# A change to a kernel

A Trainium2 kernel in raw Bass. Each change is traced through the code before it is run; then its result is given, and at the end why.

## The inputs

From the reference program:

~~~python
D_MODEL = 1024
BATCH = 1
SEQ = 256
DEPTH = 1
HEAD_DIM = 64
A_HEADS = 8
B_HEADS = 8
IDX_HEADS = 8
IDX_DIM = 64
DILATED_PATTERNS = ((128, 1), (512, 4), (2048, 16))
TOPK_MAX = 256
D_A = A_HEADS * HEAD_DIM
D_B = B_HEADS * HEAD_DIM
D_FF = ((8 * D_MODEL + 767) // 768) * 256
ROPE_THETA = 10000.0
RMS_EPS = 1e-6
BLOCK = 128
ATTN_SCALE = HEAD_DIM ** -0.5
IDX_SCALE = (IDX_DIM ** -0.5) * (IDX_HEADS ** -0.5)
IN_SPLITS = (D_A, D_A, D_A, D_B, HEAD_DIM, HEAD_DIM, IDX_HEADS * IDX_DIM, IDX_DIM, IDX_HEADS, D_MODEL, D_MODEL)
IN_OFFSETS = tuple(int(o) for o in np.cumsum(IN_SPLITS)[:-1])
D_IN = int(sum(IN_SPLITS))
MIX_WIDTH = D_MODEL
N_HEADS = (MIX_WIDTH // 2) // HEAD_DIM
N_KV_HEADS = 2
ATTN_WIDTH = N_HEADS * HEAD_DIM
KV_WIDTH = N_KV_HEADS * HEAD_DIM
CONV_CH = MIX_WIDTH - ATTN_WIDTH
CONV_GROUPS = CONV_CH // HEAD_DIM
CONV_W = 31
IN_WIDTH = ATTN_WIDTH + 2 * KV_WIDTH + 2 * CONV_CH
Q_BLOCK = 128
GRID_W = 64
ROPE_AXIS_DIM = HEAD_DIM // 2
def setup_inputs(seed=0):
    out = dict(first_inputs(seed))
    for name, value in second_inputs(seed + 1).items():
        if name != "x":
            out[name + "_2"] = value
    return out
def setup_inputs(seed=0):
    import zlib
    import numpy as np
    out = dict(_drawn_inputs(seed))
    spreads = {}
    factors = {'norm1_g_2': 3.384,
     'q_norm_g_2': 8.0,
     'k_norm_g_2': 8.0,
     'conv_b_2': 15.24,
     'conv_ln_g_2': 13.416,
     'conv_ln_b_2': 24.819,
     'norm2_g_2': 10.3,
     'final_g_2': 8.218}
    for name, (base, spread) in spreads.items():
        noise = np.random.default_rng([zlib.crc32(name.encode()), seed]).standard_normal(out[name].shape)
        drawn = base * np.exp(spread * noise) if base else spread * noise
        out[name] = __import__('jax').numpy.asarray(drawn.astype(out[name].dtype))
    for name, factor in factors.items():
        out[name] = (out[name] * factor).astype(out[name].dtype)
    return out
~~~

## The kernel

This version passes the check below. Parts that the changes do not touch are left out, as marked.

~~~python
from contextlib import ExitStack
import numpy as np
import concourse.bass as bass
from concourse import mybir
F32 = mybir.dt.float32
F32R = mybir.dt.float32r
U32 = mybir.dt.uint32
ALU = mybir.AluOpType
ACT = mybir.ActivationFunctionType
AX_X = mybir.AxisListType.X
P = 128
T = 256
TT = T // P
D = 1024
KD = D // P
HD = 64
NH = 8
FF = 2816
KF = FF // P
TOPK = 64
TAPS = 31
PAD = (TAPS - 1) // 2
POOL_TAPS = 17
PE_TAPS = 28
FIRST_TAPS = (1, 3)
TAP_BANK = (2, 0)
NKEY = 128
# ... lines 28 to 31 left out
ETOP = 16
NGATE = 2 * KD
CC = 4
EPS = 1e-6
NNORM = 6
TURNED = (0, 1, 3, 4)
SCALE = HD ** -0.5
# ... lines 39 to 43 left out
RING = 3
# ... lines 45 to 58 left out
    i, first = int(i), n - int(i)
# ... lines 60 to 72 left out
BRIDGE = {0: (0, 4, 4), 1: (8, 0, 5), 2: (18, 9, 2), 3: (8, 7, 5), "up": 5, "mean": 10, "branch": 8}
SMALL = 3 * HD + NH
C_ID, C_COS, C_SIN, C_ACOS, C_ASIN = 0, 128, 256, 384, 512
C_MEAN, C_IOTA, C_LOGC, C_CAUSAL = 640, 768, 784, 784 + 512
NCONST = 784 + 1024
G_NORM, G_QK, G_TAP, G_CONV, G_KEYS = 0, 32, 160, 160 + CC * TAPS, 160 + CC * TAPS + 3 * CC
NPARAM = G_KEYS + 2 * NKEY
# ... lines 80 to 82 left out
    half = HD // 2
# ... lines 84 to 91 left out
        row, col = (pos // 64).astype(np.float32)[:, None] * afreq, (pos % 64).astype(np.float32)[:, None] * afreq
# ... lines 93 to 108 left out
class Psum:
    POOLS = {"D": (0, 1, 2), "S": (3, 4), "T": (5, 6)}
    def __init__(self, banks, filled, emptied):
        self.banks, self.filled, self.emptied = banks, filled, emptied
        self.at, self.order, self.uses, self.turn = {}, [], [0] * 8, dict.fromkeys(self.POOLS, 0)
        self.started = 0
    def plan(self, pool, name, bank=None):
        if bank is None:
            bank = self.POOLS[pool][self.turn[pool] % len(self.POOLS[pool])]
            self.turn[pool] += 1
        self.at[name] = (bank, self.uses[bank])
        self.order.append(name)
        self.uses[bank] += 1
    def bank(self, name):
        return self.banks[self.at[name][0]]
    def start(self, pe, name, freed=None):
        assert self.order[self.started] == name, (self.order[self.started], name)
        self.started += 1
        b, n = self.at[name]
        if freed:
            pe.wait_ge(*freed)
        elif n:
            pe.wait_ge(self.emptied[b], n)
        return self.banks[b]
    def fill(self, ins, name):
        ins.then_inc(self.filled[self.at[name][0]], 1)
    def full(self, eng, name):
        b, n = self.at[name]
        eng.wait_ge(self.filled[b], n + 1)
        return self.banks[b]
    def empty(self, ins, name):
        ins.then_inc(self.emptied[self.at[name][0]], 1)
    def copied(self, eng, name):
        b, n = self.at[name]
        eng.wait_ge(self.emptied[b], n + 1)
# ... lines 144 to 154 left out
def halves_in_order(name):
    halves = [(t, half) for t in range(TT) for half in range(2)]
    return halves if name in (None, "down") else sorted(halves, key=lambda x: x[1])
def nkeys(kind, t):
    return TT if kind == "G" else t + 1
# ... lines 160 to 169 stand in the diff
                ps.plan("S", ("scores",) + units(kind)[s])
            if gate_beside(kind, s) is not None:
                ps.plan("D", ("gate", gate_beside(kind, s)))
# ... lines 173 to 203 left out
    attention("B")
    for c in range(KD):
# ... lines 206 to 213 stand in the diff
    for t in range(TT):
# ... lines 215 to 221 stand in the diff
        ps.plan(None, ("kv2", t), bank=3 + t)
    for t in range(TT):
        ps.plan(None, ("q2", t), bank=t)
# ... lines 225 to 243 left out
        for half in range(2):
            ps.plan(None, ("mix", t, half), bank=(0, 1, 2, 5)[t * 2 + half])
def kernel_body(nc, x_in, stream, consts_in, params_in, norm_final, norm2_g, final_g,
                           peer_u, peer_v, out):
    with ExitStack() as ctx:
        def sb(name, shape, dt=F32):
            return ctx.enter_context(nc.sbuf_tensor(name, shape, dt))
        def sem(name):
            return ctx.enter_context(nc.semaphore(name))
        slab = sb("slab", [P, SLAB])
        base = slab_base(nc, slab)
        def at(name, col, shape, dt=F32):
            assert col + int(np.prod(shape[1:])) <= SLAB, name
            return nc.alloc_sbuf_tensor_at(name, shape, dt, offset=base + 4 * col)
# ... lines 258 to 263 left out
        qT = {n: at(f"qT_{n}", q0 + i * D, [P, 4, T]) for i, n in enumerate(("qi", "qb", "qa", "ka"))}
        qT["q2"] = qT["qi"]
        kT = at("kT", q0 + 4 * D, [P, 2, T])
# ... lines 267 to 272 stand in the diff
        conv_in = at("conv_in", m0, [P, CC, T + 2 * PAD])
        conv_a = at("conv_a", m0 + 1144, [P, CC, T])
        conv_b = at("conv_b", m0 + 1144 + D, [P, CC, T])
# ... lines 276 to 289 left out
        X = at("residual", x0, [P, TT, D])
# ... lines 291 to 296 left out
        hn = at("hn", x0 + 8 * D, [P, TT, D])
        w0 = x0 + 10 * D
        S_sb = at("S_sb", w0, [P, 2, 512])
# ... lines 300 to 302 left out
        relu = at("relu", w0 + 3 * D, [P, 2, 512])
# ... lines 304 to 312 left out
        full = at("full", w0 + 5 * D + 512, [P, 4, 512])
        consts = sb("consts", [P, NCONST])
        params = sb("params", [P, NPARAM])
        gain2 = sb("gain2", [P, D])
# ... lines 317 to 319 left out
        sumsq = sb("sumsq", [P, 2, 2 * NNORM])
        var = sb("var", [P, 2 * NNORM])
        root = sb("root", [P, 2 * NNORM])
        rstd = sb("rstd", [P, 2 * NNORM])
        little = sb("little", [P, 24])
# ... lines 325 to 331 left out
        head_var = sb("head_var", [P, 2, NH])
        head_root = sb("head_root", [P, 2, NH])
# ... lines 334 to 346 left out
        gelu = sb("gelu", [P, ETOP])
# ... lines 348 to 353 stand in the diff
        def table(at, t, n=HD):
# ... lines 355 to 357 left out
        banks = []
        for b in range(6):
            banks.append(ctx.enter_context(nc.psum_tensor(f"bank{b}", [P, 512], F32)))
# ... lines 361 to 366 stand in the diff
        x_in_done = [sem(f"x_in{t}") for t in range(TT)]
# ... lines 368 to 377 left out
        normed = sem("normed")
# ... lines 379 to 389 left out
        ht_full = sem("ht_full")
# ... lines 391 to 397 left out
        head_sq_done = sem("head_sq_done")
        head_var_done = sem("head_var_done")
        head_root_done = sem("head_root_done")
# ... lines 401 to 406 stand in the diff
        lnorm_done = sem("lnorm_done")
        pool_step = sem("pool_step")
        tap_diag_done = sem("tap_diag_done")
        gained = sem("gained")
# ... lines 411 to 446 left out
        def _(sp):
            def load(n):
# ... lines 449 to 453 left out
                sp.dma_start(raw[r][:, :].rearrange("p (g n) -> p g n", g=2),
                             stream[first:first + 2, :, half * D:(half + 1) * D].rearrange("g p n -> p g n")).then_inc(weight_in[r], 16)
# ... lines 456 to 470 left out
            for t in range(TT):
                for half in range(2):
                    cols = slice(half * 512, (half + 1) * 512)
                    sp.wait_ge(fout_done, 2 * t + half + 1)
                    sp.dma_start(out[t * P:(t + 1) * P, cols], X[:, t, cols]).then_inc(out_done, 16)
            sp.wait_ge(out_done, 2 * 16 * TT)
        @block.tensor
        def _(pe):
# ... lines 479 to 484 left out
            def high_part(name):
                pe.wait_ge(high_done, GRANULES.index(name) + 1)
            def low_part(name):
                n = GRANULES.index(name)
                if n < NGRAN - LATE:
                    pe.wait_ge(split_done, n + 1)
                else:
                    pe.wait_ge(late_split_done, n - (NGRAN - LATE) + 1)
# ... lines 493 to 505 left out
            yT = (yT_hi, yT_lo)
# ... lines 507 to 510 left out
            def normed_turn(i):
                begin, between, end = BRIDGE[i]
                keep_warm(begin)
                for half in range(2):
                    for t in range(TT):
                        if half == 0 and t == 1:
                            keep_warm(between)
                        pe.wait_ge(normed, 2 * TT * i + 2 * t + half + 1)
                        name = ("norm", i, t, half)
                        bank = ps.start(pe, name)
                        for c in range(4):
                            k = 4 * half + c
# ... lines 523 to 528 stand in the diff
                def wait(half):
                    for t in range(TT):
# ... lines 531 to 555 stand in the diff
                        for t in range(TT):
# ... lines 557 to 566 stand in the diff
                n = GRANULES.index(gname)
                ws = [[w[n % RING][:, 0:KD * width].rearrange("p (k n) -> p k n", k=KD)[:, k] for k in range(KD)] for w in (w_hi, w_lo)]
                done = by_parts(gname, ws, source, range(KD), [bank[:, 0:width] for bank in opened], True, True)
# ... lines 570 to 584 left out
            def turn(source, name, n):
# ... lines 586 to 686 left out
            for c in range(KD):
                w = granule(f"up{c // 2}", KD)
                bank = ps.start(pe, ("up", c))
                for i in range(2):
                    part = [x[:, 4 * i:4 * i + 4, :] for x in w]
                    ins = channels(bank, i, part, (c % 2) * P, yT, range(4 * i, 4 * i + 4), 4 * i)
                ps.fill(ins, ("up", c))
# ... lines 694 to 712 stand in the diff
                                      cut(w, everything, i, slice(half * 512, (half + 1) * 512)), k == 0, k == KF - 1)
                        if j == KF // 2 - 1:
# ... lines 715 to 723 stand in the diff
                pair(f"conv{c}", ("conv", c))
            pe.wait_ge(rotated_done, 12)
            turn(lambda c: rotated[:, 0, c % 2, (c // 2) * P:(c // 2 + 1) * P], ("turn", "k2"), 4)
# ... lines 727 to 733 left out
            for c in range(CC):
                if c % 2 == 0:
# ... lines 736 to 749 stand in the diff
                ps.start(pe, ("out2", t, 0))
            half_sum(0)
# ... lines 752 to 808 left out
            for half in range(2):
                cols = slice(half * 512, (half + 1) * 512)
# ... lines 811 to 816 left out
        def _(act):
            activation = nc.scalar.activation
            steps = [0]
            def settle(ins):
                steps[0] += 1
                ins.then_inc(act_step, 1)
                act.wait_ge(act_step, steps[0])
# ... lines 824 to 827 left out
            def column(buf, n):
                return buf[:, n:n + 1]
            def square(source, t, half, n):
                settle(activation(full[:, 2 * t + half, :], source, ACT.Square, accum_out=sumsq[:, half, n:n + 1]))
            def first_part(n):
                settle(activation(column(var, n), sumsq[:, 0, n:n + 1], ACT.Copy, scale=1.0 / D, bias=EPS))
# ... lines 834 to 846 stand in the diff
                        ps.copied(act, (name, t, half))
                    n = TT * i + t
                    square(X[:, t, half * 512:(half + 1) * 512], t, half, n)
                    if half == 0:
                        first_part(n)
                        continue
                    root_of_sums(n)
                if i == 0:
# ... lines 855 to 879 stand in the diff
                    n = prepared[0]
# ... lines 881 to 885 left out
            def high_of_norm(i, halves=range(2)):
                for half in halves:
                    for t in range(TT):
                        piece = 2 * half + t
                        act.wait_ge(ht_full, 4 * i + piece + 1)
                        activation(hT_hi[:, 4 * half:4 * half + 4, t * P:(t + 1) * P],
                                   ps.bank(("norm", i, t, half))[:, :].rearrange("p (c t) -> p c t", c=4), ACT.Copy).then_inc(ht_high, 1)
# ... lines 893 to 904 left out
            def attention(kind, index, base):
                todo = units(kind)
                for s in range(len(todo) + 1):
                    if s < len(todo):
                        _, t, j = todo[s]
# ... lines 910 to 937 left out
            def sigmoid_of_gates(half):
# ... lines 939 to 941 left out
                activation(part, part, ACT.Sigmoid).then_inc(gate_done, 1)
# ... lines 943 to 971 left out
            for c in range(KD):
                act.wait_ge(merged_sum, c + 1)
                activation(merged_hi[:, c, :], ps.bank(("up", c))[:, 0:T], ACT.Copy).then_inc(merged_high, 1)
# ... lines 975 to 990 stand in the diff
                prepare(f"ffu{j}")
                if j:
                    high_of_ff(j - 1)
# ... lines 994 to 1003 stand in the diff
            for n in range(2 * TT):
                t = n % TT
                name, cols = (("kv2", t), 2 * HD) if n < TT else (("q2", t), NH * HD)
                prepare("kv" if n < TT else "q21")
# ... lines 1008 to 1017 stand in the diff
            prepare("conv3", RING)
            name = ("turn", "k2")
# ... lines 1020 to 1023 left out
            for half in range(2):
                act.wait_ge(center_done, half + 1)
                pair = slice(2 * half, 2 * half + 2)
                activation(conv_b[:, pair, :], conv_a[:, pair, :], ACT.Square).then_inc(square_done, 1)
            warm(ACT.Sqrt)
            act.wait_ge(lvar_done, 1)
            activation(rstd_c[:, 1, :], rstd_c[:, 0, :], ACT.Sqrt).then_inc(lroot_done, 1)
            warm(ACT.Silu)
            for half in range(2):
                act.wait_ge(lnorm_done, half + 1)
                for c in range(2 * half, 2 * half + 2):
                    ins = activation(conv_b[:, c, :], conv_a[:, c, :], ACT.Silu,
                                     bias=params[:, G_CONV + 2 * CC + c:G_CONV + 2 * CC + c + 1],
                                     scale=params[:, G_CONV + CC + c:G_CONV + CC + c + 1])
                settle(ins)
                activation(yT_hi[:, 4 + 2 * half:6 + 2 * half, :], conv_b[:, 2 * half:2 * half + 2, :], ACT.Copy).then_inc(conv_high, 1)
            act.dma_start(gain2[:, :], norm2_g).then_inc(gain2_done, 16)
# ... lines 1041 to 1098 left out
        def _(dve):
# ... lines 1100 to 1103 left out
            def settle(ins):
                steps[0] += 1
                ins.then_inc(dve_step, 1)
                if in_loop[0]:
                    dve.wait_ge(dve_step, loop_step)
                    dve.reg_add(loop_step, loop_step, 1)
                else:
                    dve.wait_ge(dve_step, steps[0])
            def column(buf, n):
                return buf[:, n:n + 1]
            def row(ap, n, width):
                return ap.unsqueeze(1).broadcast_to([P, n, width])
            def each(ap, n, width):
                return ap.unsqueeze(2).broadcast_to([P, n, width])
            def norm_scale(n, done):
                dve.wait_ge(root_done, done)
                settle(v.reciprocal(column(rstd, n), column(root, n)))
            def scaled_tokens(t, source, n):
                for half in range(2):
                    cols = slice(half * 512, (half + 1) * 512)
                    v.tensor_scalar(xs[:, t, cols], source[:, t, cols], column(rstd, n), None, ALU.mult).then_inc(normed, 1)
            def norm(i):
                for t in range(TT):
                    n = TT * TURNED[i] + t
                    norm_scale(n, n + 1)
                    scaled_tokens(t, X, n)
                if i == 0:
                    dve.wait_ge(consts_done, 16)
                turned_norm(i)
            def turned_norm(i):
                for half in range(2):
                    for t in range(TT):
                        bank = ps.full(dve, ("norm", i, t, half))
                        at = G_NORM + 8 * i + 4 * half
                        turned = bank[:, :].rearrange("p (c t) -> p c t", c=4)
                        v.tensor_tensor(turned, turned, each(params[:, at:at + 4], 4, P), ALU.mult).then_inc(ht_full, 1)
                    for t in range(TT):
                        low_of_norm(i, half, t)
            def low_of_norm(i, half, t):
                name = ("norm", i, t, half)
                where = (slice(None), slice(4 * half, 4 * half + 4), slice(t * P, (t + 1) * P))
# ... lines 1145 to 1152 stand in the diff
                    if then:
                        ps.copied(dve, (name, t, half))
                        then(t, slice(half * 512, (half + 1) * 512))
# ... lines 1156 to 1176 left out
            v.memset(little[:, 9:10], 1.0).then_inc(one_done, 1)
# ... lines 1178 to 1310 left out
            def normalise(kind, index, t):
# ... lines 1312 to 1317 left out
                v.tensor_tensor(y_tok[:, :].rearrange("p (h n) -> p h n", h=NH), y_bank[:, :].rearrange("p (h n) -> p h n", h=NH),
                                each(rden[:, index, t, :], NH, HD), ALU.mult).then_inc(y_emptied, 1)
# ... lines 1320 to 1325 left out
            for c in range(KD):
# ... lines 1327 to 1332 left out
                v.tensor_tensor(bank[:, 0:T], bank[:, 0:T], other, ALU.add).then_inc(merged_sum, 1)
# ... lines 1334 to 1346 stand in the diff
                part = full[:, j % 4, :]
                ps.empty(v.tensor_tensor(part, part, bank[:, :], ALU.mult), ("ffu", j))
                ps.copied(dve, ("ffu", j))
# ... lines 1350 to 1366 stand in the diff
                ins = v.tensor_scalar(X[:, t, :], hn[:, t, :], column(rstd, TT * 2 + t), None, ALU.mult)
            settle(ins)
            def head_norm(n, bank, heads):
                b = n % 2
                dve.wait_ge(head_sq_done, n + 1)
                settle(v.tensor_reduce(head_ss[:, b, 0:heads], relu[:, b, 0:heads * HD].rearrange("p (h w) -> p h w", w=HD), AX_X, ALU.add))
                v.tensor_scalar(head_var[:, b, 0:heads], head_ss[:, b, 0:heads], 1.0 / HD, EPS, ALU.mult, ALU.add).then_inc(head_var_done, 1)
                dve.wait_ge(head_root_done, n + 1)
# ... lines 1375 to 1379 left out
            def axial(t, heads, w, a, b):
# ... lines 1381 to 1385 left out
                    sine = turn_tab[:, t, 2 * w + 1, :].rearrange("p (g s w) -> p g s w", g=2, s=2)[:, g]
                    ins = v.tensor_tensor(five(b), five(z)[:, :, ::-1, :], sine.unsqueeze(1).broadcast_to([P, heads, 2, HD // 4]), ALU.mult)
# ... lines 1388 to 1398 stand in the diff
            conv_taps(8)
# ... lines 1400 to 1406 stand in the diff
                a, b = tmp[:, 1, 0:P], tmp[:, 1, P:2 * P]
                axial(t, 2, 1, a, b)
                pair = lambda ap: ap.rearrange("p (h w) -> p h w", h=2).unsqueeze(2).broadcast_to([P, 2, 2, HD])
                v.tensor_tensor(rotated[:, 0, t, 0:2 * P].rearrange("p (h s w) -> p h s w", h=2, s=2), pair(a), pair(b),
                                ALU.add).then_inc(rotated_done, 1)
# ... lines 1412 to 1414 left out
            for t in range(TT):
# ... lines 1416 to 1420 left out
                v.tensor_tensor(rotated[:, 1, t, :], rotated[:, 1, t, :], tmp[:, 1, :], ALU.add).then_inc(rotated_done, 1)
# ... lines 1422 to 1427 stand in the diff
            bank = ps.full(dve, ("mean",))
# ... lines 1429 to 1438 left out
            ps.empty(v.tensor_scalar(rstd_c[:, 0, :], bank[:, 0:T], EPS, None, ALU.add), ("var",))
# ... lines 1440 to 1443 left out
            for half in range(2):
                pair = conv_a[:, 2 * half:2 * half + 2, :]
                v.tensor_tensor(pair, pair, row(rstd_c[:, 0, :], 2, T), ALU.mult).then_inc(lnorm_done, 1)
# ... lines 1447 to 1589 left out
        def _(pool):
            def low_part(n, r):
                pool.wait_ge(high_done, n + 1)
                step = GRAIN // POOL_CUTS
                for i in range(POOL_CUTS):
                    cols = slice(i * step, (i + 1) * step)
                    ins = nc.gpsimd.tensor_tensor(w_lo[r][:, cols], raw[r][:, cols], w_hi[r][:, cols].bitcast(F32), ALU.subtract)
                ins.then_inc(split_done, 1)
# ... lines 1598 to 1607 left out
            done = 0
            for tap in range(TAPS - POOL_TAPS, TAPS):
                first = tap == TAPS - POOL_TAPS
                if not first:
                    pool.wait_ge(pool_step, done)
# ... lines 1613 to 1615 left out
                if not first:
                    pool.wait_ge(pool_step, done)
                    nc.gpsimd.tensor_tensor(conv_p[:, :], conv_p[:, :], conv_m[:, :], ALU.add).then_inc(pool_step, 1)
                    done += 1
            low_parts(before, NGRAN - LATE - 2)
            pool.wait_ge(gain2_done, 16)
            for t in range(TT):
                pool.wait_ge(normed, 2 * TT * len(TURNED) - 2 * TT + 2 * t + 2)
                nc.gpsimd.tensor_tensor(hn[:, t, :], xs[:, t, :], gain2[:, :], ALU.mult).then_inc(hn_done, 1)
            for n in range(NGRAN - LATE - 2, NGRAN - LATE):
                low_part(n, n % RING)
            u_count = pool.alloc_register("u_count")
            v_count = pool.alloc_register("v_count")
            def gather(table_in, rows, arrived, b, m, last=None):
                for i in range(2):
                    nc.gpsimd.indirect_dma_start(
                        rows[2 * m + i][:, :], None, table_in,
                        bass.IndirectOffsetOnAxis(ap=expert[:, b, 2 * m + i:2 * m + i + 1], axis=0)).then_inc(arrived[m] if i == 0 or last is None else last, 16)
# ... lines 1634 to 1681 left out
def kernel(**inputs):
# ... lines 1683 to 1689 left out
    granules = {}
# ... lines 1691 to 1701 left out
    down = chunked(a["w_down"][0])
# ... lines 1703 to 1705 left out
        both = [w_in2[:, at + c * P:at + (c + 1) * P] for at in (768, 1280)]
        granules[f"conv{c}"] = _blocks(np.concatenate(both, 1), T)[0]
    stream = np.stack([granules[n] for n in GRANULES])
    cols = lambda x: x.reshape(-1, P).T
    params = np.concatenate(
        [cols(a["norm_mix"]), cols(a["norm_ffn"]), cols(a["norm1_g_2"]), cols(a["norm2_g_2"]),
         np.broadcast_to(a["q_norm_g_2"], (P, HD)), np.broadcast_to(a["k_norm_g_2"], (P, HD)),
         a["conv_dw_2"][:, 0, :].T.reshape(CC, P, TAPS).transpose(1, 0, 2).reshape(P, CC * TAPS),
         cols(a["conv_b_2"]), cols(a["conv_ln_g_2"]), cols(a["conv_ln_b_2"]),
         a["peer_keys_2"].transpose(2, 0, 1).reshape(P, 2 * NKEY)], 1)
# ... lines 1716 to 1721 left out
    for name, x in arrays.items():
        sent[f"{name}_dram"] = np.ascontiguousarray(x)
        args.append(nc.dram_tensor(f"{name}_dram", x.shape, mybir.dt.from_np(x.dtype), kind="ExternalInput").ap())
    args.append(nc.dram_tensor("out_dram", (T, D), F32, kind="ExternalOutput").ap())
# ... lines 1726 to 1728 left out
~~~

## The check

Each version is built for the chip and then run in the instruction-level simulator with its race detector on. The run must end, and the outputs must be finite and agree with the reference within bounds. A version can fail by a data race, a semaphore race, a deadlock, NaN or inf, wrong values, a read of memory that it has not written, or a refusal by the build. The simulator fills memory that was never written with NaN and refuses most reads of bytes that still belong to an earlier tile. The race detector takes semaphore waits and drains, with what follows from them, as order. Queue order serves between TensorE's matmuls and transposes, except in the row-tile case below; on another engine it does not order a compute instruction's write after an earlier compute instruction's read, whatever the distance. It also counts as data races, when nothing orders them, two engines on one PSUM bank and 32-partition quadrant, reads included; two matmuls from different row tiles of one tiling mode into one bank and quadrant; and two Pool instructions in which different Q7 cores both read or both write the same 16 partitions, the cores being counted from each operand's start partition. A wait on an engine's compute instruction covers its earlier compute instructions. Most reads of SBUF or PSUM bytes last written under another tensor's name are refused, padding included.

## Change 1, to the kernel above

~~~diff
--- before.py
+++ after.py
@@ -160,10 +160,10 @@
 def scored_after(h):
     return {0: [0], 1: []}.get(h, [h - 1]) + ([h] if h == NH - 1 else [])
 def plan_psum(ps):
-    def norm(i):
+    def norm(i, banks=None):
         for half in range(2):
             for t in range(TT):
-                ps.plan("ST"[half], ("norm", i, t, half))
+                ps.plan("ST"[half], ("norm", i, t, half), bank=banks[2 * half + t] if banks else None)
     def attention(kind):
         for s in range(len(units(kind)) + 2):
             if s < 8:
@@ -206,8 +206,9 @@
         ps.plan("D", ("up", c))
     for half in range(2):
         for t in range(TT):
-            ps.plan("D", ("out", t, half))
-    norm(1)
+            ps.plan(None, ("out", t, half), bank=2 * half + t)
+    norm(1, (5, 6, 4, 0))
+    ps.turn["D"] = 1
     for j in range(KF // 2):
         ps.plan("D", ("ffg", j))
         ps.plan("D", ("ffu", j))
@@ -215,7 +216,7 @@
         for half in range(2):
             n = t * 2 + half
             ps.plan(None, ("down", t, half), bank=(0, 1, 2, 3)[n])
-    norm(2)
+    norm(2, (4, 5, 6, 2))
     for c in range(2):
         ps.plan(None, ("conv", c), bank=c)
     for t in range(TT):
@@ -267,6 +268,7 @@
         va = at("va", q0 + 4 * D + 512, [P, TT, 512])
         r0 = q0 + 4 * D + 512 + D
         rotated = at("rotated", r0, [P, 2, TT, 512])
+        root_home = at("root_home", r0, [P, 3 * T])
         yT_lo = at("yT_lo", r0, [P, KD, T], F32R)
         vb = at("vb", r0 + 2048, [P, TT, HD])
         v2 = at("v2", r0 + 2048 + 128, [P, TT, 2 * HD])
@@ -348,6 +350,8 @@
         mixw = sb("mixw", [P, ETOP])
         ident = consts[:, C_ID:C_ID + P]
         mean_w = consts[:, C_MEAN:C_MEAN + P]
+        root_diag, root_rows, gain_cols = root_home[:, 0:T], root_home[:, T:2 * T], root_home[:, 2 * T:2 * T + KD]
+        head_scale = little[:, 22:24]
         iota = consts[:, C_IOTA:C_IOTA + 16]
         final_gain = consts[:, C_LOGC:C_LOGC + D]
         keysT = params[:, G_KEYS:G_KEYS + 2 * NKEY].rearrange("p (w n) -> p w n", w=2)
@@ -361,6 +365,7 @@
         hn_tile = ctx.enter_context(nc.psum_tensor("bank6_7", [P, 1024], F32))
         banks += [hn_tile[:, 0:512], hn_tile[:, 512:1024]]
         y_bank = banks[7]
+        spread = banks[7][:, 0:T]
         ps = Psum(banks, filled, emptied)
         plan_psum(ps)
         weight_in = [sem(f"weight_in{r}") for r in range(RING)]
@@ -401,6 +406,11 @@
         conv_sig = sem("conv_sig")
         conv_done = sem("conv_done")
         center_done = sem("center_done")
+        root_diag_done = sem("root_diagonal_done")
+        spread_done = sem("root_spread_done")
+        ff_scaled = sem("gate_scaled")
+        conv_scaled = sem("conv_scaled")
+        columns_done = sem("norm_final_columns_in")
         square_done = sem("square_done")
         lvar_done = sem("lvar_done")
         lroot_done = sem("lroot_done")
@@ -523,6 +533,21 @@
                             ins = nc.tensor.transpose(bank[:, c * P:(c + 1) * P], xs[:, t, k * P:(k + 1) * P], ident)
                         ps.fill(ins, name)
                 keep_warm(end, banks[0] if i == 3 else y_bank)
+            def raw_turn(i, name, half):
+                for t in range(TT):
+                    ps.copied(pe, (name, t, half))
+                    norm_name = ("norm", i, t, half)
+                    bank = ps.start(pe, norm_name)
+                    for c in range(4):
+                        k = 4 * half + c
+                        ins = nc.tensor.transpose(bank[:, c * P:(c + 1) * P], X[:, t, k * P:(k + 1) * P], ident)
+                    ps.fill(ins, norm_name)
+            def spread_roots(n):
+                pe.wait_ge(root_diag_done, n)
+                for t in range(TT):
+                    cols = slice(t * P, (t + 1) * P)
+                    ins = mm(spread[:, cols], mean_w, root_diag[:, cols], start=True, stop=True)
+                ins.then_inc(spread_done, 1)
             def halves_of(fresh):
                 if fresh is None:
                     return [range(KD)]
@@ -531,25 +556,32 @@
                         ps.copied(pe, ("norm", fresh, t, half))
                     return range(4 * half, 4 * half + 4)
                 return (wait(half) for half in range(2))
-            def by_parts(name, ws, source, chunks, outs, first, last):
-                high_part(name)
-                for t, out_ap in enumerate(outs):
+            def by_parts(name, ws, source, chunks, outs, first, last, between=None):
+                def high_products(t):
                     for k, w in zip(chunks, ws[0]):
                         for x in source:
-                            mm(out_ap, x[:, k, t * P:(t + 1) * P], w, start=first and k == chunks[0] and x is source[0], stop=False)
+                            mm(outs[t], x[:, k, t * P:(t + 1) * P], w, start=first and k == chunks[0] and x is source[0], stop=False)
+                def low_products(t):
+                    for k, w in zip(chunks, ws[1]):
+                        ins = mm(outs[t], source[0][:, k, t * P:(t + 1) * P], w, start=False, stop=last and k == chunks[-1])
+                    return ins
+                high_part(name)
+                high_products(0)
+                if between:
+                    low_part(name)
+                    done = [low_products(0)]
+                    between(done[0])
+                    high_products(1)
+                    return done + [low_products(1)]
+                high_products(1)
                 low_part(name)
-                done = []
-                for t, out_ap in enumerate(outs):
-                    for k, w in zip(chunks, ws[1]):
-                        ins = mm(out_ap, source[0][:, k, t * P:(t + 1) * P], w, start=False, stop=last and k == chunks[-1])
-                    done.append(ins)
-                return done
-            def wide(name, source, banks_of, half, first, last):
+                return [low_products(0), low_products(1)]
+            def wide(name, source, banks_of, half, first, last, between=None):
                 n = GRANULES.index(name)
                 ws = [[w[n % RING][:, :].rearrange("p (g k n) -> p k g n", g=2, k=4)[:, k] for k in range(4)] for w in (w_hi, w_lo)]
                 outs = [bank[:, :].rearrange("p (g n) -> p g n", g=2) for bank in banks_of]
-                return by_parts(name, ws, source, range(4 * half, 4 * half + 4), outs, first, last)
-            def tokens(name, granules, source, tail=(), fresh=None, parts=None):
+                return by_parts(name, ws, source, range(4 * half, 4 * half + 4), outs, first, last, between)
+            def tokens(name, granules, source, tail=(), fresh=None, parts=None, between=None):
                 opened = [ps.start(pe, (name, t) + tail) for t in range(TT)]
                 for half, gname in enumerate(granules):
                     if fresh is not None:
@@ -557,10 +589,10 @@
                             ps.copied(pe, ("norm", fresh, t, half))
                     if parts:
                         parts(half)
-                    done = wide(gname, source, opened, half, half == 0, half == 1)
+                    done = wide(gname, source, opened, half, half == 0, half == 1, between if half else None)
                     if half == 0:
                         partly_read(gname, done[1])
-                for t in range(TT):
+                for t in range(1 if between else 0, TT):
                     ps.fill(done[t], (name, t) + tail)
             def narrow(name, gname, source, width):
                 opened = [ps.start(pe, (name, t)) for t in range(TT)]
@@ -694,19 +726,26 @@
             def merged_half(half):
                 for c in range(4 * half, 4 * half + 4):
                     ps.copied(pe, ("up", c))
+            def first_half_of_norm(ins):
+                ps.fill(ins, ("out", 0, 1))
+                raw_turn(1, "out", 0)
             for half in range(2):
                 tokens("out", (f"wo{2 * half}", f"wo{2 * half + 1}"), (merged_hi, merged_lo), tail=(half,),
-                       parts=None if half else merged_half)
-            normed_turn(1)
+                       parts=None if half else merged_half, between=first_half_of_norm if half else None)
+            raw_turn(1, "out", 1)
             for j in range(KF // 2):
                 pair(f"ffg{j}", ("ffg", j), fresh=None if j else 1)
                 pair(f"ffu{j}", ("ffu", j))
+                if j == 0:
+                    spread_roots(1)
             accs = [[ps.start(pe, ("down", t, half)) for half in range(2)] for t in range(TT)]
             for j in range(KF // 2):
                 w = granule(f"dn{j}", 2)
                 pe.wait_ge(ff_done, j + 1)
-                for t in range(TT):
-                    for half in range(2):
+                for t, half in halves_in_order(None if j < KF // 2 - 1 else "last"):
+                    if j == KF // 2 - 1 and (t, half) == (1, 1):
+                        raw_turn(2, "down", 0)
+                    for _ in range(1):
                         for i in range(2):
                             k = 2 * j + i
                             ins = mm3(accs[t][half][:, :], cut((ff_hi, ff_lo), everything, k, slice(t * P, (t + 1) * P)),
@@ -715,9 +754,10 @@
                             ps.fill(ins, ("down", t, half))
                 if j < KF // 2 - 1:
                     partly_read(f"dn{j}", ins)
-            normed_turn(2)
+            raw_turn(2, "down", 1)
             for c in range(2):
                 pair(f"conv{c}", ("conv", c), fresh=None if c else 2)
+            spread_roots(2)
             narrow("kv2", "kv", hT, T)
             tokens("q2", ("q20", "q21"), hT)
             for c in range(2, CC):
@@ -736,14 +776,14 @@
                     pe.wait_ge(conv_done, c // 2 + 1)
                 ins = mm(bank[:, 0:T], mean_w, conv_a[:, c, :], start=c == 0, stop=c == CC - 1)
             ps.fill(ins, ("mean",))
-            def half_sum(q):
+            def half_sum(q, between=None):
                 half = q // 2
                 opened = [ps.bank(("out2", t, q % 2)) for t in range(TT)]
-                done = wide(f"wp{q}", yT, opened, half, half == 0, half == 1)
+                done = wide(f"wp{q}", yT, opened, half, half == 0, half == 1, between)
                 if half == 0:
                     partly_read(f"wp{q}", done[1])
                 else:
-                    for t in range(TT):
+                    for t in range(1 if between else 0, TT):
                         ps.fill(done[t], ("out2", t, q % 2))
             for t in range(TT):
                 ps.copied(pe, ("y", "G", t))
@@ -834,13 +874,13 @@
             def root_of_sums(n):
                 activation(column(root, n), sumsq[:, 1, n:n + 1], ACT.Sqrt, scale=1.0 / D,
                            bias=column(var, n)).then_inc(root_done, 1)
-            def norm_sums(i, name=None):
-                if i:
+            def norm_sums(i, name=None, halves=range(2)):
+                if i and 0 in halves:
                     warm(ACT.Sqrt)
-                else:
+                elif i == 0:
                     act.wait_ge(one_done, 1)
                     activation(little[:, 10:11], little[:, 9:10], ACT.Sqrt)
-                for t, half in halves_in_order(name):
+                for t, half in [x for x in halves_in_order(name) if x[1] in halves]:
                     if name is None:
                         act.wait_ge(x_in_done[t], 16)
                     else:
@@ -855,25 +895,32 @@
                     prepare("qi0", 0)
             def both_sums():
                 warm(ACT.Sqrt)
-                for t, half in halves_in_order("down"):
+                def of_residual(t, half):
                     first, second = TT * 2 + t, TT * 3 + t
-                    cols = slice(half * 512, (half + 1) * 512)
                     ps.copied(act, ("down", t, half))
-                    square(X[:, t, cols], t, half, first)
+                    square(X[:, t, half * 512:(half + 1) * 512], t, half, first)
                     if half == 0:
                         first_part(first)
                         settle(activation(column(var, second), sumsq[:, 0, first:first + 1], ACT.Copy, scale=EPS / D, bias=EPS * EPS))
                     else:
                         settle(activation(column(var, second), sumsq[:, 1, first:first + 1], ACT.Identity, scale=EPS / D,
                                           bias=column(var, second)))
-                    act.wait_ge(gained, 2 * t + half + 1)
-                    square(hn[:, t, cols], t, half, second)
-                    if half == 0:
-                        settle(activation(column(var, second), sumsq[:, 0, second:second + 1], ACT.Identity, scale=1.0 / D,
-                                          bias=column(var, second)))
-                    else:
-                        root_of_sums(second)
-                        root_of_sums(first)
+                for t in range(TT):
+                    of_residual(t, 0)
+                high_of_norm(2)
+                for t in range(TT):
+                    first, second = TT * 2 + t, TT * 3 + t
+                    of_residual(t, 1)
+                    for half in range(2):
+                        act.wait_ge(gained, 2 * t + half + 1)
+                        square(hn[:, t, half * 512:(half + 1) * 512], t, half, second)
+                        if half == 0:
+                            settle(activation(column(var, second), sumsq[:, 0, second:second + 1], ACT.Identity, scale=1.0 / D,
+                                              bias=column(var, second)))
+                    root_of_sums(second)
+                    settle(activation(head_scale[:, t:t + 1], sumsq[:, 1, second:second + 1], ACT.Identity, scale=1.0 / D,
+                                      bias=column(var, second)))
+                    root_of_sums(first)
             prepared = [0]
             def prepare(name, ahead=RING - 1):
                 while prepared[0] <= min(GRANULES.index(name) + ahead, NGRAN - 1):
@@ -975,16 +1022,19 @@
                 if c % 2:
                     prepare(f"up{c // 2}", RING)
             prepare("wo3")
-            norm_sums(1, "out")
+            norm_sums(1, "out", [0])
+            high_of_norm(1)
+            norm_sums(1, "out", [1])
             act.dma_start(gain2[:, :], norm_final).then_inc(norm_final_done, 16)
-            high_of_norm(1)
+            act.dma_start(gain_cols[:, :], norm_final[0:1, :].rearrange("o (c p) -> p (o c)", p=P), allow_slow_non_contiguous=True).then_inc(columns_done, 16)
             def high_of_ff(j):
                 act.wait_ge(ff_full, j + 1)
                 activation(ff_hi[:, 2 * j:2 * j + 2, :], full[:, j % 4, :].rearrange("p (c t) -> p c t", c=2),
                            ACT.Copy).then_inc(ff_high, 1)
             for j in range(KF // 2):
                 prepare(f"ffg{j}")
-                bank = ps.full(act, ("ffg", j))
+                bank = ps.bank(("ffg", j))
+                act.wait_ge(ff_scaled, j + 1)
                 if j >= 4:
                     act.wait_ge(ff_done, j - 3)
                 ps.empty(activation(full[:, j % 4, :], bank[:, :], ACT.Silu), ("ffg", j))
@@ -994,10 +1044,10 @@
             high_of_ff(KF // 2 - 1)
             prepare(f"dn{KF // 2 - 1}")
             both_sums()
-            high_of_norm(2)
             def gate_of_conv(c):
                 prepare(f"conv{c}")
-                bank = ps.full(act, ("conv", c))
+                bank = ps.bank(("conv", c))
+                act.wait_ge(conv_scaled, c + 1)
                 activation(conv_b[:, c, :], bank[:, T:2 * T], ACT.Sigmoid).then_inc(conv_sig, 1)
             gate_of_conv(0)
             gate_of_conv(1)
@@ -1008,10 +1058,12 @@
                 bank = ps.full(act, name)
                 if n >= 2:
                     act.wait_ge(head_var_done, n - 1)
-                activation(relu[:, n % 2, 0:cols], bank[:, 0:cols], ACT.Square).then_inc(head_sq_done, 1)
+                act.wait_ge(root_diag_done, 2)
+                activation(relu[:, n % 2, 0:cols], bank[:, 0:cols], ACT.Square, scale=column(rstd, TT * 3 + t)).then_inc(head_sq_done, 1)
                 act.wait_ge(head_var_done, n + 1)
                 nh = cols // HD
-                activation(head_root[:, n % 2, 0:nh], head_var[:, n % 2, 0:nh], ACT.Sqrt).then_inc(head_root_done, 1)
+                activation(head_root[:, n % 2, 0:nh], head_var[:, n % 2, 0:nh], ACT.Sqrt,
+                           scale=head_scale[:, t:t + 1]).then_inc(head_root_done, 1)
             gate_of_conv(2)
             gate_of_conv(3)
             warm(ACT.Exp)
@@ -1145,8 +1197,33 @@
                 dve.wait_ge(ht_high, 4 * i + 2 * half + t + 1)
                 ps.empty(v.tensor_tensor(hT_lo[where], ps.bank(name)[:, :].rearrange("p (c t) -> p c t", c=4),
                                          hT_hi[where].bitcast(F32), ALU.subtract), name)
-            def residual(name, then=None):
-                for t, half in halves_in_order(name):
+            def gain_of_norm(i, half, t):
+                bank = ps.full(dve, ("norm", i, t, half))
+                at = G_NORM + 8 * i + 4 * half
+                columns = gain_cols[:, 4 * half:4 * half + 4] if i == 2 else params[:, at:at + 4]
+                turned = bank[:, :].rearrange("p (c t) -> p c t", c=4)
+                v.tensor_tensor(turned, turned, each(columns, 4, P), ALU.mult).then_inc(ht_full, 1)
+            def raw_norm(i, name, add):
+                for part in ((0, 0), (1, 0), (0, 1)):
+                    add(*part)
+                for half in range(2):
+                    if half:
+                        add(1, 1)
+                    for t in range(TT):
+                        gain_of_norm(i, half, t)
+                    for t in range(TT):
+                        low_of_norm(i, half, t)
+            def diagonal_of_roots(n):
+                for t in range(TT):
+                    ins = v.tensor_scalar(root_diag[:, t * P:(t + 1) * P], ident, column(rstd, n + t), float(CC * P), ALU.mult, ALU.mult)
+                ins.then_inc(root_diag_done, 1)
+            def copy_spread(n, home):
+                dve.wait_ge(spread_done, n)
+                settle(v.tensor_copy(home, spread))
+            def spread_of(home):
+                return row(home, 2, T)
+            def residual(name, then=None, parts=None):
+                for t, half in parts or halves_in_order(name):
                     bank = ps.full(dve, (name, t, half))
                     part = X[:, t, half * 512:(half + 1) * 512]
                     ps.empty(v.tensor_tensor(part, part, bank[:, :], ALU.add), (name, t, half))
@@ -1334,13 +1411,23 @@
                 if c:
                     low_of_merged(c - 1)
             low_of_merged(KD - 1)
-            residual("out")
-            norm(1)
+            raw_norm(1, "out", lambda t, half: residual("out", parts=[(t, half)]))
+            for t in range(TT):
+                norm_scale(TT + t, TT + t + 1)
+            diagonal_of_roots(TT)
+            def scale_gate(j):
+                bank = ps.full(dve, ("ffg", j))
+                both = bank[:, :].rearrange("p (c t) -> p c t", c=2)
+                v.tensor_tensor(both, both, spread_of(root_rows), ALU.mult).then_inc(ff_scaled, 1)
             def low_of_ff(j):
                 dve.wait_ge(ff_high, j + 1)
                 part = (slice(None), slice(2 * j, 2 * j + 2))
                 v.tensor_tensor(ff_lo[part], full[:, j % 4, :].rearrange("p (c t) -> p c t", c=2),
                                 ff_hi[part].bitcast(F32), ALU.subtract).then_inc(ff_done, 1)
+            dve.wait_ge(columns_done, 16)
+            settle(v.tensor_tensor(gain_cols[:, :], gain_cols[:, :], params[:, G_NORM + 2 * KD:G_NORM + 3 * KD], ALU.mult))
+            copy_spread(1, root_rows)
+            scale_gate(0)
             for j in range(KF // 2):
                 bank = ps.full(dve, ("ffu", j))
                 ps.copied(dve, ("ffg", j))
@@ -1350,17 +1437,26 @@
                 v.memset(flag[:, :], 0.0).then_inc(ff_full, 1)
                 if j:
                     low_of_ff(j - 1)
+                if j < KF // 2 - 1:
+                    scale_gate(j + 1)
             low_of_ff(KF // 2 - 1)
             for i in range(PE_TAPS):
                 ins = v.tensor_scalar(tap_diag[i], ident, tap_weight(TAPS - PE_TAPS + i, 3), None, ALU.mult)
             ins.then_inc(tap_diag_done, 1)
+            def add_down(t, half):
+                bank = ps.full(dve, ("down", t, half))
+                part = X[:, t, half * 512:(half + 1) * 512]
+                ps.empty(v.scalar_tensor_tensor(part, bank[:, :], column(rstd, TT + t), part, ALU.mult, ALU.add), ("down", t, half))
+            raw_norm(2, "down", add_down)
             dve.wait_ge(norm_final_done, 16)
-            residual("down", then=lambda t, cols: v.tensor_tensor(hn[:, t, cols], X[:, t, cols], gain2[:, cols],
-                                                                  ALU.mult).then_inc(gained, 1))
+            for t in range(TT):
+                for half in range(2):
+                    cols = slice(half * 512, (half + 1) * 512)
+                    ps.copied(dve, ("down", t, half))
+                    v.tensor_tensor(hn[:, t, cols], X[:, t, cols], gain2[:, cols], ALU.mult).then_inc(gained, 1)
             for t in range(TT):
                 norm_scale(TT * 3 + t, TT * 2 + 2 * t + 1)
-                scaled_tokens(t, hn, TT * 3 + t)
-            turned_norm(2)
+            diagonal_of_roots(TT * 3)
             dve.wait_ge(root_done, TT * 4)
             settle(v.reciprocal(rstd[:, TT * 2:TT * 3], root[:, TT * 2:TT * 3]))
             for t in range(TT):
@@ -1388,11 +1484,18 @@
                 settle(ins)
             settle(v.memset(conv_in[:, :, 0:PAD], 0.0))
             settle(v.memset(conv_in[:, :, PAD + T:], 0.0))
+            def conv_scale(c):
+                bank = ps.full(dve, ("conv", c))
+                both = bank[:, :].rearrange("p (c t) -> p c t", c=2)
+                v.tensor_tensor(both, both, spread_of(S_sb[:, 0, 0:T]), ALU.mult).then_inc(conv_scaled, 1)
             def conv_input(c):
-                bank = ps.full(dve, ("conv", c))
+                bank = ps.bank(("conv", c))
                 dve.wait_ge(conv_sig, c + 1)
                 ps.empty(v.tensor_tensor(conv_in[:, c, PAD:PAD + T], bank[:, 0:T], conv_b[:, c, :], ALU.mult), ("conv", c))
                 ps.copied(dve, ("conv", c))
+            copy_spread(2, S_sb[:, 0, 0:T])
+            conv_scale(0)
+            conv_scale(1)
             conv_input(0)
             conv_taps(lead)
             conv_input(1)
@@ -1400,7 +1503,7 @@
             for t in range(TT):
                 bank = ps.full(dve, ("kv2", t))
                 dve.wait_ge(head_sq_done, t + 1)
-                v.tensor_copy(v2[:, t, :], bank[:, 2 * HD:4 * HD])
+                v.tensor_scalar(v2[:, t, :], bank[:, 2 * HD:4 * HD], column(rstd, TT * 3 + t), None, ALU.mult)
                 ins = head_norm(t, bank, 2)
                 ps.empty(ins, ("kv2", t))
                 ps.copied(dve, ("kv2", t))
@@ -1422,6 +1525,7 @@
                 rotated_count[0] += 1
                 dve.wait_ge(rotated_done, rotated_count[0])
             for c in range(2, CC):
+                conv_scale(c)
                 conv_input(c)
                 conv_taps(4)
             attention("G", 2, None)
~~~

### Trace

1. The diff, hunk by hunk.
 - `plan_psum`: `out` moves to banks 0 to 3, `norm(1)` to (5,6,4,0), `norm(2)` to (4,5,6,2); the D turn is set to 1.
 - `root_home` is 768 words at `r0`, over `rotated` and `yT_lo`. It holds `root_diag`, `root_rows` and `gain_cols`. `head_scale` is `little[:, 22:24]`; `spread` is bank 7, columns 0 to 255.
 - Five new semaphores.
 - PE: `raw_turn` transposes `X`; `spread_roots` is new; `by_parts` gains `between`; `normed_turn(1)` and `normed_turn(2)` go.
 - ACT: sums split by half, `high_of_norm` moved, DMA into `gain_cols`, scaled head squares and roots, waits on `ff_scaled` and `conv_scaled`.
 - DVE: `raw_norm`, `diagonal_of_roots`, `copy_spread`, `scale_gate`, `conv_scale`, `add_down`. `norm(1)`, `scaled_tokens(t, hn, TT * 3 + t)` and `turned_norm(2)` go.

2. PSUM order. The plan lists out (0,0),(1,0),(0,1),(1,1), then norm 1 as (t0,h0),(t1,h0),(t0,h1),(t1,h1). PE starts two banks per `tokens("out")` call, then `raw_turn(1, "out", 0)` from inside the second, then half 1. The assertion in `start` is met. Norm (1, t1, h1) takes bank 0, last used by out (0,0), and `start` waits `emptied[0]`. With the turn at 1, ffg0 takes bank 1, ffu0 bank 2, ffg1 bank 0. All of these follow earlier uses by count.

3. Does `raw_turn` inside the second out call deadlock? PE calls `ps.fill(ins, ("out", 0, 1))` first, then waits until out (0,0) and (1,0) are emptied. DVE adds (0,0),(1,0),(0,1) in that order, then does the half 0 gains. All three fills have been issued, so PE proceeds. DVE then reaches `add(1, 1)`, whose fill follows `low_products(1)`. No cycle. The last down trip, j = 10, runs (0,0),(1,0),(0,1), then `raw_turn(2, "down", 0)`, then (1,1), with the same adds on DVE. It closes likewise.

4. Are the ACT counts for these two norms right? `ht_full` rises by four per norm in `gain_of_norm`, in the order (half, t). `high_of_norm(1)` waits 5 to 8 and `high_of_norm(2)` 9 to 12, and both match. `root_done` is 2 after norm 0 and 4 after norm 1; `both_sums` makes 5 (second, t0), 6 (first), 7, 8. DVE waits 3, 4, then 5 and 7, then 8. These agree.

5. `spread` in bank 7. PE waits `root_diag_done` at 1, after ffu0. DVE reaches `diagonal_of_roots(TT)` without needing ffg0, so there is no cycle. `mean_w` times a diagonal carrying `float(CC * P)` = 512 gives the roots if `mean_w` holds 1/512; its contents are left out. `copy_spread` waits `spread_done`; the second diagonal write follows that wait, so PE's first read of `root_diag` is ordered before it.

6. `gain_cols`: ACT issues the DMA after out (1,1) is emptied, hence after the `up` matmuls read `yT_lo`. DVE waits `columns_done` at 16, then settles the product with the norm1 gains under the same tensor name. The reads in `gain_of_norm(2)` come later. The later writes to `rotated` follow settles. Closed.

7. The algebra: the gate is scaled before Silu, and the other factor is scaled once at `add_down` by `column(rstd, TT + t)`. Keys and queries divide by sqrt(head_var × `head_scale`), where `head_scale` is the inverse square of the root, and the `v2` values get the root directly. The numbers are consistent. Whether `little` columns 22 and 23 are otherwise used, and whether `hT_hi` shares bytes with `merged_hi`, lies in left-out lines.

8. Which waits belonged to the removed blocks? `normed` is raised in `scaled_tokens`, by `.then_inc(normed, 1)`, twice per token tile, so 2 × TT = 4 per norm. Before the change four norms raised it: `norm(0)`, `norm(1)`, `scaled_tokens(t, hn, ...)`, and the last norm, for totals 4, 8, 12, 16. `TURNED = (0, 1, 3, 4)` has length four, which agrees with the 16.

9. What does the new code raise in their place? `raw_norm` calls `add`, `gain_of_norm` and `low_of_norm`. `gain_of_norm` raises `ht_full`; `low_of_norm` raises the bank's `emptied`; `diagonal_of_roots` raises `root_diag_done`. None raises `normed`. No added line in the diff names `normed`. So eight increments are gone: after norm 0 the value is 4, and the last norm can bring it only to 8.

10. Are the readers of `normed` adjusted? PE's `normed_turn(i)` still has `pe.wait_ge(normed, 2 * TT * i + 2 * t + half + 1)`. At i = 0 it asks for 1, 3, 2, 4, which is met. At i = 3, a case its own line `banks[0] if i == 3 else y_bank` handles, it asks for 13, 15, 14, 16. Pool keeps `pool.wait_ge(normed, 2 * TT * len(TURNED) - 2 * TT + 2 * t + 2)`: 16 - 4 + 2 = 14 for t = 0 and 16 for t = 1. The value stops at 8.

11. Could an unseen line raise `normed` by eight? Unseen lines are the same in both versions. If they held eight more increments, the passing version's waits of 13 to 16 would have been met before the last norm wrote `xs`, leaving Pool's read of `xs` unordered. The passing version therefore ends at 16 and the changed one at 8.

12. Consequence: Pool stops before its `hn` product and never raises `hn_done`; its later `low_part` and gathers stay behind that wait. PE stops in the final `normed_turn(3)` at 13. DVE then waits for a norm bank that PE never fills, and SP never sees `fout_done`. This happens on every schedule.

13. Ranking: the hang on `normed` is certain. The early `hT` write beside `merged_hi` cannot be settled from the printed lines, and nothing printed shows a race before the hang. The forecast is a deadlock, with Pool waiting for 14 and PE for 13 while `normed` can reach at most 8.

Verdict before the run: it deadlocks (chance of passing: 3 in 100).

### Result

The version deadlocked.

~~~text
DeadlockException: Deadlock detected!
simulate(): machine quiescent with 28 timeline(s) still parked — deadlock:
  core 0 I-289: parked on SemWait { wait: SyncWait { sync_type: semaphore, id: 139, ant_name: Some("split_done"), wait_mode: sem_ge_imm, wait_value: Some(74), wait_reg: None }, receive_overhead_ns: 0 }
  core 0 I-3784: parked on SemWait { wait: SyncWait { sync_type: semaphore, id: 129, ant_name: Some("normed"), wait_mode: sem_ge_imm, wait_value: Some(13), wait_reg: None }, receive_overhead_ns: 12 }
  core 0 I-5142: parked on SemWait { wait: SyncWait { sync_type: semaphore, id: 141, ant_name: Some("ht_full"), wait_mode: sem_ge_imm, wait_value: Some(13), wait_reg: None }, receive_overhead_ns: 8 }
  core 0 I-6387: parked on SemWait { wait: SyncWait { sync_type: semaphore, id: 103, ant_name: Some("filled_bank3"), wait_mode: sem_ge_imm, wait_value: Some(23), wait_reg: None }, receive_overhead_ns: 7 }
[cut]
~~~

## Trying a fix

Steps 8 to 12 found this fault: `normed` ends at 8, so the printed wait for 13 cannot pass; `ht_full` 13 and `filled_bank3` 23 follow from it. The message is cut before any Pool wait for 14. Both readers of `normed` must count two raising norms.

~~~diff
--- before.py
+++ after.py
@@ -526,5 +526,5 @@
                         if half == 0 and t == 1:
                             keep_warm(between)
-                        pe.wait_ge(normed, 2 * TT * i + 2 * t + half + 1)
+                        pe.wait_ge(normed, 2 * TT * min(i, 1) + 2 * t + half + 1)
                         name = ("norm", i, t, half)
                         bank = ps.start(pe, name)
@@ -1725,5 +1725,5 @@
             pool.wait_ge(gain2_done, 16)
             for t in range(TT):
-                pool.wait_ge(normed, 2 * TT * len(TURNED) - 2 * TT + 2 * t + 2)
+                pool.wait_ge(normed, 2 * TT + 2 * t + 2)
                 nc.gpsimd.tensor_tensor(hn[:, t, :], xs[:, t, :], gain2[:, :], ALU.mult).then_inc(hn_done, 1)
             for n in range(NGRAN - LATE - 2, NGRAN - LATE):
~~~

PE now waits for 1 to 4 in the first norm and 5 to 8 in the last, and Pool for 6 and 8, which the two remaining norms supply. Each wait still covers the `xs` half it guards. The banks, `ht_full` and `root_done` counts were already consistent. The risks are a left-out reader of `normed`, another use of `little` columns 22 and 23, or a race that the hang hid; none shows in printed lines. Chance of passing: 82 in 100.

The patched version passed the check.

The run confirms that both waits can be met once their counts are 5 to 8 for PE and 6 and 8 for Pool; the patched version was not run on a chip. The patch cures the fault and gives up no part of the change. Neither hunk was tested alone. That `filled_bank3` 23 belongs to the last norm rests on left-out plan lines. "Both readers" rests on there being no reader in the left-out lines.

## Why change 1 failed

The deciding rule is arithmetic in the code: a wait above the most that a semaphore can reach never ends. Before the change, one raising norm for each entry of `TURNED` kept both thresholds reachable. A chip would hang too (not run); the Trainium skill's page on debugging hangs lists unsatisfiable semaphore waits as a cause.

The trace in hindsight. The forecast was right, by the real cause. Steps 8 to 10 decided it.

Step 7 holds only if its "root" is read as `rstd`, the value that `diagonal_of_roots` spreads, and not as the buffer `root`: "`head_scale` is the inverse square of the root". It holds the scaled sum plus `column(var, second)`, the square of `root`, so the inverse square of `rstd`; and `v2` is multiplied by `column(rstd, TT * 3 + t)`, the reciprocal of `root`.

Steps 5 and 7 rested on left-out lines for the contents of `mean_w`, for `little` columns 22 and 23, and for `hT_hi` beside `merged_hi`. The patched version keeps those lines and passed, so the check found no fault there.

To carry over. When a change removes calls that raise a counting semaphore, recount the value it has reached at each surviving wait on it, on every engine, and compare the threshold, including one computed from an index or a list length.
